# A change to a kernel

A Trainium2 kernel in Tile. Each change is traced through the code before it is run; then its result is given, and at the end why.

## The inputs

From the reference program:

~~~python
D_MODEL = 1024
BATCH = 1
SEQ = 512
DEPTH = 2
GRID_W = 64
CTX_LEN = 256
HEAD_DIM = 64
ATTN_DIM = D_MODEL // 2
N_Q_HEADS = ATTN_DIM // HEAD_DIM
N_KV_HEADS = N_Q_HEADS // 4
Q_PER_KV = N_Q_HEADS // N_KV_HEADS
KV_DIM = N_KV_HEADS * HEAD_DIM
GMLP_DIM = D_MODEL - ATTN_DIM
GMLP_GROUP_DIM = 128
N_GMLP_GROUPS = GMLP_DIM // GMLP_GROUP_DIM
CHUNK = 128
MIX_DIM = ATTN_DIM + GMLP_DIM
IN_DIM = ATTN_DIM + 2 * KV_DIM + 2 * GMLP_DIM
FF_DIM = 4 * D_MODEL
Q_BLOCK = 128
ROPE_THETA = 10000.0
EPS = 1e-6
N_MOD = 6
kernel_name = "hybrid_gmlp_gqa_prefix_dit"
_drawn_inputs = setup_inputs
def setup_inputs(seed: int = 0) -> dict:
    key = jax.random.key(seed)
    ks = jax.random.split(key, 17)
    f32 = jnp.float32
    nrm = lambda k, shape, s: (jax.random.normal(k, shape, f32) * s)
    gain = lambda k, shape: 1.0 + 0.02 * jax.random.normal(k, shape, f32)
    return {
        "x": nrm(ks[0], (BATCH, SEQ, D_MODEL), 1.0),
        "c": nrm(ks[1], (BATCH, D_MODEL), 1.0),
        "ctx": nrm(ks[2], (BATCH, CTX_LEN, D_MODEL), 1.0),
        "c_ctx": nrm(ks[3], (D_MODEL,), 1.0),
        "w_mod": nrm(ks[4], (DEPTH, D_MODEL, N_MOD * D_MODEL), D_MODEL ** -0.5),
        "b_mod": nrm(ks[5], (DEPTH, N_MOD * D_MODEL), 0.02),
        "norm1_g": gain(ks[6], (DEPTH, D_MODEL)),
        "w_in": nrm(ks[7], (DEPTH, D_MODEL, IN_DIM), D_MODEL ** -0.5),
        "q_norm_g": gain(ks[8], (DEPTH, HEAD_DIM)),
        "k_norm_g": gain(ks[9], (DEPTH, HEAD_DIM)),
        "gmlp_norm_g": gain(ks[10], (DEPTH, GMLP_DIM)),
        "w_spatial": nrm(ks[11], (DEPTH, N_GMLP_GROUPS, CHUNK, CHUNK), CHUNK ** -0.5),
        "b_spatial": gain(ks[12], (DEPTH, N_GMLP_GROUPS, CHUNK)),
        "w_out": nrm(ks[13], (DEPTH, MIX_DIM, D_MODEL), MIX_DIM ** -0.5),
        "norm2_g": gain(ks[14], (DEPTH, D_MODEL)),
        "w_ff1": nrm(ks[15], (DEPTH, D_MODEL, FF_DIM), D_MODEL ** -0.5),
        "w_ff2": nrm(ks[16], (DEPTH, FF_DIM, D_MODEL), FF_DIM ** -0.5),
    }
def setup_inputs(seed=0):
    import zlib
    import numpy as np
    out = dict(_drawn_inputs(seed))
    spreads = {}
    factors = {'ctx': 3.367,
     'norm1_g': 4.145,
     'q_norm_g': 8.0,
     'k_norm_g': 8.0,
     'gmlp_norm_g': 7.095,
     'b_spatial': 7.271,
     'norm2_g': 2.863}
    for name, (base, spread) in spreads.items():
        noise = np.random.default_rng([zlib.crc32(name.encode()), seed]).standard_normal(out[name].shape)
        drawn = base * np.exp(spread * noise) if base else spread * noise
        out[name] = __import__('jax').numpy.asarray(drawn.astype(out[name].dtype))
    for name, factor in factors.items():
        out[name] = (out[name] * factor).astype(out[name].dtype)
    return out
~~~

## The kernel

This version passes the check below. Parts that the changes do not touch are left out, as marked.

~~~python
from contextlib import ExitStack, nullcontext
import numpy as np
import concourse.bass as bass
import concourse.tile as tile
from concourse import mybir
from concourse._compat import with_exitstack
F32 = mybir.dt.float32
F32R = mybir.dt.float32r
I32 = mybir.dt.int32
AF = mybir.ActivationFunctionType
ALU = mybir.AluOpType
AX = mybir.AxisListType
D = 1024
KT = 8
SEQ = 512
CTX = 256
T = SEQ + CTX
DEPTH = 2
HD = 64
EPS = 1e-6
GELU_A = 0.044715
GELU_S = GELU_A * float(np.sqrt(2.0 / np.pi))
PK1 = {"c": (0, 8), "cc": (8, 16), "bmod": (16, 112), "ng": (112, 144), "gn": (144, 152), "ident": (152, 280), "sel": (280, 312)}
PK2 = {"qg": (0, 64), "kg": (64, 128), "bs": (128, 640)}
PAR = {"KF": 1, "XO": 1, "MS": 3, "KB": 6, "S0": 200.0, "S2": 1.0, "BK": 1, "CS": 0, "S1": 2400.0, "NS": 2, "CX": 0,
       "FM0": 'DA', "FM1": '', "FC": 7, "MP": [0, 1], "YC": [0, 1], "YK": [0], "RM": {}, "WP": ['out1', 'out0'],
# ... lines 27 to 33 stand in the diff
    return lambda: left.pop()() if left else None
class Flow:
    def __init__(self):
        self.vt = 0.0
        self.todo = []
        self.n = 0
        self.fillers = []
        self.busy = False
    def defer(self, delay, fn):
        self.n += 1
        self.todo.append((self.vt + delay, self.n, fn))
        self.todo.sort(key=lambda e: e[:2])
    def tick(self, ns=0.0):
        self.vt += ns
        if self.busy:
            return
        self.busy = True
        while self.todo and self.todo[0][0] <= self.vt:
            self.todo.pop(0)[2]()
        self.busy = False
    def fill(self, until):
        while self.vt < until:
# ... lines 56 to 58 left out
            else:
                try:
                    if next(self.fillers[0]) == "wait":
# ... lines 62 to 70 left out
    def step(self):
        while self.fillers:
            try:
                if next(self.fillers[0]) != "wait":
# ... lines 75 to 86 left out
EARLY = [f"A{i}" for i in range(7, 3, -1)] + [f"B{i}" for i in range(7)] + ["C0", "C1"] + [f"A{i}" for i in range(7, 3, -1)]
PLAN = (("w0", "w1", "x0", "kv", "A0", "u2", "A1", "A2", "u3", "x1", "B0", "B1", "B2"),
        ("u0", "u3", "A0", "A1", "kv", "u1", "u2", "B0", "B1"))
def block_order():
# ... lines 91 to 93 left out
    for l in range(DEPTH):
# ... lines 95 to 98 left out
        for s in PLAN[l]:
            if s[0] in "uw":
                o.append(("u", l, int(s[1])))
            elif s in ("A0", "B0"):
                o += tok(l, 3 if s == "A0" else 4)
        o += tok(l, 1) + tok(l, 2)
        if l == 0:
            o += mod(4) + mod(5)
            rest = mod(6) + mod(7) + mod(8) + mod(9) + mod(10) + mod(11)
            n = 0
            for c in FILL0:
                if c == "m":
                    o.append(rest.pop(0))
                else:
                    if n % 4 == 0:
                        o.append(("out", 0, 0, n // 4))
                    n += 1
            o += rest
# ... lines 117 to 129 stand in the diff
    nc = tc.nc
    vec, act, pe, pool_e = nc.vector, nc.scalar, nc.tensor, nc.gpsimd
    fl = Flow()
    const = ctx.enter_context(tc.tile_pool(name="const", bufs=1))
    units = ctx.enter_context(tc.tile_pool(name="units", bufs=1))
    ring = ctx.enter_context(tc.tile_pool(name="ring", bufs=1))
    tmp = ctx.enter_context(tc.tile_pool(name="tmp", bufs=1))
    psum = ctx.enter_context(tc.tile_pool(name="psum", bufs=1, space=bass.MemoryType.PSUM))
    seq = [0]
    def nm(s):
        seq[0] += 1
        return f"{s}_{seq[0]}"
    def unit(tag, shape, dt=F32R):
        return units.tile(shape, dt, tag=tag, name=nm(tag))
    def tw(shape, dt=F32):
        return tmp.tile(shape, dt, tag="w", name=nm("w"), bufs=3)
    def tsm(shape, dt=F32):
        return tmp.tile(shape, dt, tag="s", name=nm("s"), bufs=3)
    def tk(shape, dt=F32R):
        return tmp.tile(shape, dt, tag="k", name=nm("k"), bufs=1)
    def small(n, dt=F32, tag="m", bufs=9):
        return tmp.tile([128, n], dt, tag=tag, name=nm(tag), bufs=bufs)
    def pa():
        return psum.tile([128, 1024], F32, tag="a", name=nm("pa"), bufs=2)
    def pb(shape=(128, 512)):
        return psum.tile(list(shape), F32, tag="b", name=nm("pb"), bufs=2)
    def pt(shape=(128, 512)):
        return psum.tile(list(shape), F32, tag="t", name=nm("pt"), bufs=2)
    def mm(out, a, b, start, stop, n):
        pe.matmul(out, a, b, start=start, stop=stop)
        fl.vt += max(n / 2.4, 113.0) + 3.0
    def split(hi, lo, src, eng=None):
        act.copy(hi, src)
        (eng or vec).tensor_tensor(out=lo, in0=src, in1=hi.bitcast(F32), op=ALU.subtract)
    order = block_order()
    dram = {"mod": w_mod, "tok": w_tok, "u": w_u, "out": w_out, "ff1": w_ff1, "ff2": w_ff2}
    state = {"pos": 0, "live": 0, "freed": 0}
    ready = []
    RING = 4
    held = []
    def convert():
# ... lines 171 to 183 stand in the diff
            early = EARLY[state["pos"]] if state["pos"] < len(EARLY) else None
            if early:
                raw = unit(early, [128, 1024], F32)
            elif key[0] == "mod":
                raw = ring.tile([128, 1024], F32, tag="hi", name=nm("hi"), bufs=RING)
            else:
                raw = ring.tile([128, 1024], F32, tag="raw", name=nm("raw"), bufs=2)
            nc.sync.dma_start(raw, src)
            if key[0] == "mod":
                ready.append((key, raw, None))
# ... lines 194 to 215 stand in the diff
    def release(n=1):
        state["freed"] += n
        fl.defer(PAR["REL"], settle)
    def rsqrt(v, n):
        yi = small(n, I32)
        vec.tensor_scalar(yi, v.bitcast(I32), -0.5, 1595932665.0, op0=ALU.mult, op1=ALU.add)
        y = yi.bitcast(F32)
        t, r = small(n), small(n)
        vec.tensor_tensor(out=t, in0=y, in1=y, op=ALU.mult)
        vec.scalar_tensor_tensor(out=t, in0=t, scalar=-0.703952253, in1=v, op0=ALU.mult, op1=ALU.mult)
        vec.scalar_tensor_tensor(out=y, in0=t, scalar=1.681914091, in1=y, op0=ALU.add, op1=ALU.mult)
        vec.tensor_tensor(out=t, in0=y, in1=y, op=ALU.mult)
        vec.tensor_tensor(out=r, in0=t, in1=v, op=ALU.mult)
        vec.tensor_scalar(t, r, 0.375, -1.25, op0=ALU.mult, op1=ALU.add)
        vec.tensor_tensor(out=t, in0=t, in1=r, op=ALU.mult)
        vec.scalar_tensor_tensor(out=y, in0=t, scalar=1.875, in1=y, op0=ALU.add, op1=ALU.mult)
        return y
    c1 = const.tile([128, 312], F32, name="c1")
    nc.sync.dma_start(c1, pk1)
    P1 = lambda k: c1[:, PK1[k][0]:PK1[k][1]]
    ident = P1("ident")
    ones = const.tile([128, 128], F32, name="ones")
    pool_e.memset(ones, 1.0)
    X = [unit(f"X{i}", [128, 2, T], F32) for i in range(4)]
    for i in range(4):
        nc.sync.dma_start(X[i][:, :, 0:SEQ], xT[i][:, :, 0:SEQ])
    xk = lambda k: X[k // 2][:, k % 2, :]
    sc = const.tile([128, 8, 2], F32, name="silu")
    cin = c1[:, 0:16].rearrange("p (c k) -> p k c", c=2)
# ... lines 245 to 251 stand in the diff
    def mod_chunk(l, j, lag=1200.0):
        ps = pb()
        ns = PAR["NS"] if j < 4 else 4
        rows = ns * 32
        for kb in range(4):
            w = take("mod", l, j, kb)[0]
            for k2 in range(2):
                k = kb * 2 + k2
                q = (k % ns) * 32
                pe.matmul(ps[q:q + 32, :], S32[:, k, :], w[:, k2 * 512:(k2 + 1) * 512], start=k < ns, stop=k >= KT - ns)
            fl.vt += 490.0
            if l or j > 3:
                release()
            if kb < 3:
                yield
        tr = (tw if l == 0 and j < 4 else tsm)([128, 512])
        vec.transpose(tr[0:rows], ps[0:rows])
        def fin():
            p4 = pt((128, 4, 2))
            for a in range(4):
                pe.matmul(p4[a * 32:a * 32 + 32], P1("sel")[0:rows], tr[0:rows].rearrange("p (m a i) -> p a m i", m=4, a=4)[:, a, :, 0:2], start=True, stop=True)
# ... lines 273 to 278 left out
    def mod_wide(l):
        raw = tk([128, 2, 512], F32)
# ... lines 281 to 316 left out
    def mod_store(l, j, src):
        b0 = PK1["bmod"][0] + l * 48 + j * 4
        vec.tensor_tensor(out=modT[l][:, j * 4:j * 4 + 4, :], in0=src, in1=c1[:, b0:b0 + 4].unsqueeze(2).broadcast_to([128, 4, 2]), op=ALU.add)
        if j // 2 in (1, 4):
            w, k0 = (0 if j // 2 == 1 else 1), (j % 2) * 4
# ... lines 322 to 331 left out
        for _ in gen:
            fl.tick()
    class Norm:
# ... lines 335 to 338 left out
        def step(self, k):
            off, n = self.off, self.n
# ... lines 341 to 345 left out
            sq = (tw if self is cx and PAR['SQ'] else tsm)([128, n])
# ... lines 347 to 349 left out
        def sums(self, *others):
            every = (self,) + others
            ps = pt()
# ... lines 353 to 371 left out
        def apply(self, h, ks=range(KT), between=None):
            l, w, off, n, cond = self.l, self.w, self.off, self.n, self.cond
            B = lambda k: modT[l][:, w * 24 + k, cond:cond + 1]
            def low(k, t):
                (pool_e if k % 2 < PAR['LP'].get('%d%d%d' % (l, w, off // 256), 0) else vec).scalar_tensor_tensor(out=h[k][:, 1, off:off + n], in0=t, scalar=B(k), in1=h[k][:, 0, off:off + n].bitcast(F32), op0=ALU.add, op1=ALU.subtract)
            last = None
            for k in ks:
# ... lines 379 to 383 left out
                last = (k, t)
# ... lines 385 to 395 left out
    class TokProj:
# ... lines 397 to 401 left out
        def passes(self, k):
            if k // 4 not in self.wb:
                self.wb[k // 4] = take(*self.key, k // 4)
            hi, lo = self.wb[k // 4]
# ... lines 406 to 408 left out
        def bank(self, tp):
            ps = (pt if self.early else pb)((128, 2, 256))
            self.left -= 1
            for t in range(2):
                ts = slice((tp * 2 + t) * 128, (tp * 2 + t + 1) * 128)
                for k in range(KT):
                    for i, (a, b) in enumerate(self.passes(k)(ts)):
                        mm(ps[:, t, :], a, b, k == 0 and i == 0, k == KT - 1 and i == 2, 256)
                    if k % 4 == 3:
                        if self.left == 0 and t == 1:
                            release()
                        fl.tick()
            self.sink(tp, ps)
            fl.tick()
        def wide(self, ks=range(KT)):
            if 0 in ks:
                self.left -= 2
                self.ps = [pa().rearrange("p (t n) -> p t n", t=2) for _ in range(2)]
            for k in ks:
                for t in range(4):
                    ts = slice(t * 128, t * 128 + 128)
                    for i, (a, b) in enumerate(self.passes(k)(ts)):
                        mm(self.ps[t // 2][:, t % 2, 0:256], a, b, k == 0 and i == 0, k == KT - 1 and i == 2, 256)
                fl.tick()
            if KT - 1 in ks:
# ... lines 434 to 442 stand in the diff
    def w8(wb, R):
        whi, wlo = wb
        return [(whi[:, k * 128:k * 128 + 128], wlo[:, k * 128:k * 128 + 128], R[k][:, 0, :], R[k][:, 1, :]) for k in range(KT)]
    def w4(wb, m, R):
        whi, wlo = wb
# ... lines 448 to 459 stand in the diff
            for hf in range(2):
                gb = lambda a: g[:, a, :].unsqueeze(1).broadcast_to([128, 4, 32])
                vec.tensor_tensor(out=G[:, i, 0, :, hf * 32:hf * 32 + 32], in0=cs[:, 0], in1=gb(hf), op=ALU.mult)
# ... lines 463 to 469 stand in the diff
        g0 = PK1["gn"][0] + l * 4
        vec.tensor_scalar_mul(gnh, c1[:, g0:g0 + 4], 0.5)
        return P2, G, ws, gnh
    def layer(l, h, nxt, K, kv=None, kv0=0):
        last = l == DEPTH - 1
        TQ = SEQ if last else T
        NP = TQ // 256
        dense = DENSE[l]
        nd, dn = len(dense), dense[0][1]
        P2, G, ws, gnh = K
        kA = unit("B0", [128, 2, T])
        kB = unit("B1", [128, 2, T])
        V = unit("B2", [128, 6, 2, 128])
        Q = []
        def qk(ps4, tp, nh, which):
            sq = tsm([128, 2, nh, 64])
            act.activation(sq, ps4, AF.Square)
            ss = small(2 * nh)
            vec.tensor_reduce(out=ss.rearrange("p (a b) -> p a b", b=nh), in_=sq, axis=AX.X, op=ALU.add)
            t1 = tw([128, 2, nh, 64])
# ... lines 490 to 554 left out
        U = [unit(f"C{i}", [128, 2, T], F32) for i in range(2)]
        def gelu2(dst, src, shape):
# ... lines 557 to 560 left out
            if dst is None:
                dst = t
# ... lines 563 to 565 left out
        def u_part(m, part):
            off, n = ((0, SEQ), (SEQ, CTX))[part]
            if part == 0:
                upart[m] = take("u", l, m)
            ps = (pt if PAR["BK"] == 2 and m and not part else pb)()[:, 0:n]
# ... lines 571 to 575 left out
        def u_tile(m):
            wb = take("u", l, m)
            ps = pb() if nd == 1 and m < 2 else pa()
# ... lines 579 to 585 left out
        def sink_g(gp):
            def f(tp, ps):
                v = gelu2(None, ps.rearrange("p t n -> p (t n)"), [128, 512])
                st = small(24, tag="bn", bufs=2).rearrange("p (a b) -> p a b", b=6)
# ... lines 590 to 622 left out
        with region('proj%d' % l):
            gproj = {}
            for s in PLAN[l]:
# ... lines 626 to 631 left out
                else:
                    gp = "AB".index(s[0])
                    if s[1] == "0":
                        gproj[gp] = TokProj(l, 3 + gp, h, NP, sink_g(gp))
                    gproj[gp].bank(int(s[1]))
        with region('q%d' % l):
            for g in range(2):
                qp = TokProj(l, 1 + g, h, NP, sink_q(g))
                for tp in range(NP):
                    qp.bank(tp)
        GM = []
        def make_gm():
            for g in range(4):
                gm = unit(f"A{g}", [128, 2, T])
                src = U[g // 2][:, g % 2, 0:TQ]
                act.copy(gm[:, 0, 0:TQ], src)
                (pool_e if g > 1 else vec).tensor_tensor(out=gm[:, 1, 0:TQ], in0=src, in1=gm[:, 0, 0:TQ].bitcast(F32), op=ALU.subtract)
                GM.append(gm)
        def gate(i, m, off, n, src):
            for a, b, cond in ((0, SEQ, 0), (SEQ, T, 1)):
                s, e = max(a, off), min(b, off + n)
# ... lines 653 to 659 stand in the diff
                    yield "wait"
# ... lines 661 to 666 stand in the diff
                        else:
                            if q == 0:
# ... lines 669 to 675 stand in the diff
                            post(m, off)
                        yield
        done = [0, 0]
        def attn_tile(j, blk, hh, qt, st):
            kvh = j // 2
            ctxq = blk == 2
            koff, nk = (SEQ, CTX) if ctxq else (0, T)
            nkt = nk // 128
            qs = slice(blk * 256 + qt * 128, blk * 256 + qt * 128 + 128)
            ps = pa()
            for o in range(0, nk, 512):
                n = min(512, nk - o)
                for i, kk in enumerate((kA, kB)):
                    mm(ps[:, o:o + n], Q[j][:, hh, qs], kk[:, kvh, koff + o:koff + o + n], i == 0, i == 1, n)
            nmx = small(1)
            vec.tensor_reduce(out=nmx, in_=ps[:, 0:nk], axis=AX.X, op=ALU.max, negate=True)
            p = tw([128, nk])
            sm = small(1)
            act.activation(p, ps[:, 0:nk], AF.Exp, bias=nmx, accum_out=sm)
            rv = small(1)
            vec.reciprocal(rv, sm)
            if hh == 0:
                st["rc", qt] = small(128, tag="rc", bufs=4)
            pool_e.tensor_copy(st["rc", qt][:, hh * 64:hh * 64 + 64], rv.broadcast_to([128, 64]))
            def second():
                if qt == 0:
                    st[hh] = (unit(f"A{4 + 2 * hh}", [128, nkt, 256]), unit(f"A{5 + 2 * hh}", [128, nkt, 256]))
                pth, ptl = st[hh]
                d = slice(qt * 128, qt * 128 + 128)
                step = min(3, nkt)
                for k0 in range(0, nkt, step):
                    tp_ = pt()
                    for kt in range(k0, k0 + step):
                        pe.transpose(tp_[:, (kt - k0) * 128:(kt - k0) * 128 + 128], p[:, kt * 128:kt * 128 + 128], ident)
                    src = tp_[:, 0:step * 128].rearrange("p (a b) -> p a b", b=128)
                    act.copy(pth[:, k0:k0 + step, d], src)
                    vec.tensor_tensor(out=ptl[:, k0:k0 + step, d], in0=src, in1=pth[:, k0:k0 + step, d].bitcast(F32), op=ALU.subtract)
                fl.vt += 110.0 * nkt
                if qt == 1:
# ... lines 715 to 722 stand in the diff
                for kt in range(nkt):
                    for s in (pth, ptl):
                        mm(o[:, 0:256], V[:, koff // 128 + kt, kvh, :], s[:, kt, :], n == 0, n == 2 * nkt - 1, 256)
                        n += 1
                if hh == 1:
# ... lines 728 to 734 stand in the diff
                    vec.tensor_tensor(out=mix, in0=o[:, 256:512], in1=mix, op=ALU.mult)
                    b = slice(blk * 256, blk * 256 + 256)
                    split(Q[j][:, 0, b], Q[j][:, 1, b], mix, pool_e if l in PAR['QP'] else vec)
                    done[ctxq] += 1
            fl.defer(PAR["T%d" % l] if not ctxq else PAR["TC"], second)
        def attention(blks, period):
            goal = fl.vt
            for j in range(4):
                for f in turns[0:3 + NP * (1 + j // 2)]:
                    f()
                for blk in blks:
                    st = {}
                    for hh in range(2):
                        for qt in range(2):
                            attn_tile(j, blk, hh, qt, st)
                            fl.tick()
                            if last:
                                goal += period
                                fl.fill(goal)
# ... lines 754 to 769 left out
        if last:
            order2 = ((0, 256, 0), (256, 256, 0))
            gates = [lambda: done[0] == 8] * 2
        else:
            order2 = ((512, 256, 1), (0, 512, 0))
            gates = [lambda: done[1] == 4, lambda: done[0] == 8]
        n2 = {p[0]: Norm(l, 1, *p) for p in order2}
        h2, held = [], []
        def finish2(nr):
            if not h2:
                h2.extend(unit(f"A{k}", [128, 2, T]) for k in range(8))
            nr.finish_later(h2)
        def outpost(m, off):
            nr = n2[off]
            nr.step(m)
            if m == 7:
                if done[0] == 8:
                    finish2(nr)
                else:
                    held.append(nr)
        fl.fillers = [gm_out(), proj4(("out", l, 1), Q, 2, [[p[0:2]] for p in order2], "b", outpost, gates)]
        with region('att%d' % l):
            if not last:
                fl.fillers = [mods((4, 5)), mixed(fl.fillers[0], mods((6, 7, 8, 9, 10, 11))), fl.fillers[1]]
                attention((2,), PAR["PC"])
            attention((0, 1), PAR["P%d" % l])
        with region('aend%d' % l):
            while done[0] < 8:
                fl.fill(fl.vt + 500.0)
# ... lines 799 to 806 stand in the diff
            act.activation(r, src, AF.Relu)
            hi = hd[:, 0, off:off + n]
            lo = hd[:, 1, off:off + n]
            if len(src.shape) == 3:
                hi, lo = (a.rearrange("p (a b) -> p a b", a=src.shape[1]) for a in (hi, lo))
            act.activation(hi, r, AF.Square)
# ... lines 813 to 856 stand in the diff
                if wide is not None:
# ... lines 858 to 867 stand in the diff
                    post = lambda m, off: nc.sync.dma_start(outT[m], xk(m)[:, 0:SEQ])
                elif end:
                    more(96)
                    n1 = {p[0]: Norm(1, 0, *p) for p in ((0, 512, 0), (512, 256, 1))}
                    passes = [[(0, 512)], [(512, 256)]]
                    def post(m, off):
                        nr = n1[off]
                        nr.step(m)
                        if m == 7:
# ... lines 877 to 890 stand in the diff
            with tc.manual_schedule(engines=eng):
                steady(range(PAR["FC"]))
            with region('ffz%d' % l):
                steady(range(PAR["FC"], 8))
        else:
            steady(range(8))
    def start():
        nonlocal held
        for k in range(KT):
# ... lines 900 to 905 left out
        fl.tick(PAR["S2"])
        lat.apply(h0, range(4))
        kv0.passes(0)
        run(mod_chunk(0, 1, PAR["S1"]))
        for k in range(KT if PAR['CL'] == 0 else 0):
# ... lines 911 to 942 left out
    held = None
    cx.bcast()
    cx.apply(h0)
    h1, K1 = [], []
# ... lines 947 to 949 left out
def _layout(x, c, ctx, c_ctx, w_mod, b_mod, norm1_g, w_in, q_norm_g, k_norm_g, gmlp_norm_g, w_spatial, b_spatial,
            w_out, norm2_g, w_ff1, w_ff2):
    A = lambda a: np.asarray(a)
    C = np.ascontiguousarray
    f = np.float32
    L = DEPTH
    o = {}
    xt = np.concatenate([A(x)[0].T, A(ctx)[0].T], axis=1)
    o["xT"] = C(xt.reshape(4, 2, 128, T).transpose(0, 2, 1, 3))
    col = lambda v: A(v).reshape(-1, 128).T
    ng = np.stack([A(norm1_g), A(norm2_g)], 1)
    o["pk1"] = C(np.concatenate([col(A(c)[0]), col(c_ctx), col(b_mod), col(ng), col(gmlp_norm_g), np.eye(128, dtype=f), np.tile(np.eye(32, dtype=f), (4, 1))], axis=1))
    perm = np.arange(64).reshape(2, 2, 16).transpose(1, 0, 2).reshape(64)
    rows = lambda a: np.broadcast_to(a[:, None, :], (L, 128, a.shape[-1]))
    o["pk2"] = C(np.concatenate([rows(A(q_norm_g)[:, perm]), rows(A(k_norm_g)[:, perm]), rows(A(b_spatial).reshape(L, 512))], axis=2))
# ... lines 965 to 967 left out
    ang = np.stack([r[:, None] * inv, cl[:, None] * inv], axis=1).astype(f).reshape(4, 128, 32)
    o["rope"] = C(np.stack([np.cos(ang), np.sin(ang)]).astype(f).transpose(2, 0, 1, 3))
    o["wsT"] = C(A(w_spatial).transpose(0, 3, 1, 2).reshape(L, 128, 512))
    o["w_mod"] = C(A(w_mod).reshape(L, 4, 2, 128, 12, 512).transpose(0, 4, 1, 3, 2, 5).reshape(L, 12, 4, 128, 1024))
    w = A(w_in)
    wq = w[:, :, 0:512].reshape(L, D, 8, 64)[..., perm].reshape(L, D, 512)
    wk = w[:, :, 512:640].reshape(L, D, 2, 64)[..., perm].reshape(L, D, 128)
    wt = np.concatenate([wk, w[:, :, 640:768], wq, w[:, :, 1280:1792]], axis=2)
    o["w_tok"] = C(wt.reshape(L, 2, 4, 128, 5, 256).transpose(0, 4, 1, 3, 2, 5).reshape(L, 5, 2, 128, 1024))
    o["w_u"] = C(w[:, :, 768:1280].reshape(L, 8, 128, 4, 128).transpose(0, 3, 2, 1, 4).reshape(L, 4, 128, 1024))
# ... lines 978 to 989 stand in the diff
        a = lay[name]
        arrays[f"in_{name}"] = a
        args.append(nc.dram_tensor(f"in_{name}", a.shape, mybir.dt.from_np(a.dtype), kind="ExternalInput").ap())
    out = nc.dram_tensor("out_T", (8, 128, SEQ), F32, kind="ExternalOutput").ap()
    with tile.TileContext(nc) as tc:
        trunk(tc, *args, out)
    r = _run(nc, [arrays], core_ids=[0])
    o = np.asarray(r.results[0]["out_T"]).reshape(D, SEQ)
    return np.ascontiguousarray(o.T)[None]
~~~

## The check

Each version is built for the chip and then run in the instruction-level simulator with its race detector on. The run must end, and the outputs must be finite and agree with the reference within bounds. A version can fail by a data race, a semaphore race, a deadlock, NaN or inf, wrong values, a read of memory that it has not written, or a refusal by the build. The simulator fills memory that was never written with NaN and refuses most reads of bytes that still belong to an earlier tile. Tile gives a tile its slot at its first write; tiles of one tag take their slots in the order in which the code first writes them, while other ready work may be reordered; a deadlock over slots is found when the kernel is built.

## Change 1, to the kernel above

~~~diff
--- before.py
+++ after.py
@@ -27,7 +27,7 @@
        "QP": [1], "R1": [1], "R2": [1], "SK": [0], "VG": [], "VL": [0], "LP": {}, "SQ": 0, "CL": 0, "MQ": 0,
        "FG0": [[0, 1], [2, 3]], "FG1": [[0, 1], [2], [3]], "QK0": 10000.0, "QK1": 9300.0, "TURN0": 3600.0,
        "TURN1": 5800.0, "G0": 13600.0, "G1": 22100.0, "T0": 6600.0, "T1": 7000.0, "TC": 1000.0, "PV0": 3100.0,
-       "PV1": 9800.0, "NC": 21600.0, "REL": 4100.0, "NP": 14, "P0": 1600.0, "P1": 3400.0, "PC": 1300.0,
+       "PV1": 9800.0, "NC": 21600.0, "REL": 4100.0, "SW": 9000.0, "NP": 14, "P0": 1600.0, "P1": 3400.0, "PC": 1300.0,
        "N001": 3500.0, "N010": 1800.0, "N011": 2000.0, "N101": 2600.0, "N110": 2000.0, "N111": 3900.0}
 def once(fn):
     left = [fn]
@@ -117,13 +117,11 @@
         else:
             o += [("out", l, 0, nb) for nb in range(4)]
         o += [("out", l, 1, nb) for nb in range(4)]
-        o += [("ff1", l, m) for m in range(4)]
+        o += [("ff1", l, m) for m in (0, 16, 1, 17)]
         for ch in range(8):
-            if ch < 7:
-                o.append(("ff1", l, ch * 4 + 4))
+            if ch:
+                o += [("pair", l, 2 * ch + i) for i in range(2)]
             o += [("ff2", l, ch, nb) for nb in range(4)]
-            if ch < 7:
-                o += [("ff1", l, ch * 4 + 4 + i) for i in range(1, 4)]
     return o
 @with_exitstack
 def trunk(ctx: ExitStack, tc: tile.TileContext, xT, pk1, pk2, rope, wsT, w_mod, w_tok, w_u, w_out, w_ff1, w_ff2, outT):
@@ -171,13 +169,19 @@
         if held:
             split(*held.pop(0))
     def pump():
-        while state["live"] < RING and state["pos"] < len(order):
+        while state["pos"] < len(order):
             key = order[state["pos"]]
             if key == ("ctx",):
                 for i in range(4):
                     nc.sync.dma_start(X[i][:, :, SEQ:T], xT[i][:, :, SEQ:T])
                 state["pos"] += 1
                 continue
+            if key[0] == "pair":
+                if not pump_pair(key):
+                    return
+                continue
+            if state["live"] >= RING:
+                return
             src = dram[key[0]]
             for i in key[1:]:
                 src = src[i]
@@ -194,22 +198,64 @@
                 state["pos"] += 1
                 state["live"] += early is None
                 continue
-            hi = ring.tile([128, 1024], F32R, tag="hi", name=nm("hi"), bufs=RING)
-            lo = ring.tile([128, 1024], F32R, tag="lo", name=nm("lo"), bufs=RING)
+            hi, lo = slot()
             if held is None:
                 split(hi, lo, raw, pool_e if "%s%d" % key[:2] in PAR["WP"] else vec)
             else:
                 held.append((hi, lo, raw))
             ready.append((key, hi, lo))
             state["pos"] += 1
-            state["live"] += 1
+    def slot():
+        state["live"] += 1
+        return (ring.tile([128, 1024], F32R, tag=t, name=nm(t), bufs=RING) for t in ("hi", "lo"))
+    half = {"raw": None, "next": 0.0, "busy": False}
+    def pump_pair(key):
+        _, l, p = key
+        if half["raw"] is None:
+            if state["live"] + 1 > RING or half["busy"]:
+                return False
+            raws = []
+            for m in (p, p + 16):
+                raw = ring.tile([128, 1024], F32, tag="raw", name=nm("raw"), bufs=2)
+                nc.sync.dma_start(raw, w_ff1[l, m])
+                raws.append(raw)
+            ra, rb = raws
+            hi, lo = slot()
+            split(hi, lo, ra)
+            qh, ql = (ring.tile([128, 512], F32R, tag=t, name=nm(t), bufs=1) for t in ("qh", "ql"))
+            split(qh, ql, rb[:, 512:1024])
+            half["busy"] = True
+            a11, a12, a21, a22 = ra[:, 0:512], ra[:, 512:1024], rb[:, 0:512], rb[:, 512:1024]
+            tt = pool_e.tensor_tensor
+            tt(out=a11, in0=a11, in1=a21, op=ALU.subtract)
+            tt(out=a21, in0=a21, in1=a22, op=ALU.add)
+            tt(out=a22, in0=a22, in1=a11, op=ALU.subtract)
+            tt(out=a12, in0=a12, in1=a22, op=ALU.subtract)
+            half["raw"] = (raws, (hi, lo), (qh, ql))
+            half["next"] = fl.vt + PAR["SW"]
+            fl.defer(PAR["SW"], pump)
+        if fl.vt < half["next"] and not half.get("force"):
+            return False
+        if state["live"] + 2 > RING:
+            return False
+        (ra, rb), al, q = half["raw"]
+        be = tuple(slot())
+        split(*be, rb)
+        ga = tuple(slot())
+        split(*ga, ra)
+        half["raw"] = None
+        state["pos"] += 1
+        ready.append((key, (al, q), (be, ga)))
+        return True
     def settle():
         state["live"] -= state["freed"]
         state["freed"] = 0
         pump()
     def take(*key):
         if not ready:
+            half["force"] = True
             settle()
+            half["force"] = False
         k, hi, lo = ready.pop(0)
         assert k == key, (k, key)
         return hi, lo
@@ -245,7 +291,7 @@
     act.activation(sc, cin, AF.Tanh, scale=0.5)
     vec.scalar_tensor_tensor(out=sc, in0=sc, scalar=1.0, in1=cin, op0=ALU.add, op1=ALU.mult)
     vec.tensor_scalar_mul(sc, sc, 0.5)
-    S32 = const.tile([128, 8, 32], F32, name="S32")
+    S32 = unit("H0", [128, 8, 32], F32)
     vec.tensor_copy(S32.rearrange("p k (r c) -> p k r c", c=2), sc.unsqueeze(2).broadcast_to([128, 8, 16, 2]))
     modT = [const.tile([128, 48, 2], F32, name=f"modT{l}") for l in range(DEPTH)]
     Amod = [[const.tile([128, 8, 2], F32, name=f"A{l}{w}") for w in range(2)] for l in range(DEPTH)]
@@ -434,9 +480,9 @@
                 for tp in range(2):
                     self.sink(tp, self.ps[tp][:, :, 0:256])
     DENSE = {0: ((0, 384), (384, 384)), 1: ((0, 512),)}
-    def fm_mms(dst, pairs, off, n):
-        tot, i = 3 * len(pairs), 0
-        for whi, wlo, rhi, rlo in pairs:
+    def fm_mms(dst, pairs, off, n, k0=0, k1=None):
+        tot, i = 3 * len(pairs), 3 * k0
+        for whi, wlo, rhi, rlo in pairs[k0:k1]:
             for a, b in ((whi, rhi), (whi, rlo), (wlo, rhi)):
                 mm(dst, a, b[:, off:off + n], i == 0, i == tot - 1, n)
                 i += 1
@@ -448,12 +494,13 @@
         o = (m % 2) * 128
         return [(whi[:, k * 256 + o:k * 256 + o + 128], wlo[:, k * 256 + o:k * 256 + o + 128], R[k][:, 0, :], R[k][:, 1, :]) for k in range(4)]
     def consts(l):
-        k2 = const.tile([128, 640], F32, tag="k2", name=nm("k2"))
+        kg = unit("H2", [128, 1664], F32)
+        k2 = kg[:, 0:640]
         nc.scalar.dma_start(k2, pk2[l])
         P2 = lambda k: k2[:, PK2[k][0]:PK2[k][1]]
         cs = tw([128, 2, 4, 32])
         nc.scalar.dma_start(cs, rope)
-        G = const.tile([128, 2, 2, 4, 64], F32, tag="G", name=nm("G"))
+        G = kg[:, 640:1664].rearrange("p (a b t d) -> p a b t d", a=2, b=2, t=4)
         for i, nme, s in ((0, "qg", HD ** -0.5), (1, "kg", 1.0)):
             g = P2(nme).rearrange("p (a b) -> p a b", a=2)
             vec.tensor_scalar_mul(g, g, s)
@@ -463,7 +510,7 @@
                 vec.scalar_tensor_tensor(out=G[:, i, 1, :, hf * 32:hf * 32 + 32], in0=cs[:, 1], scalar=(-1.0, 1.0)[hf], in1=gb(1 - hf), op0=ALU.mult, op1=ALU.mult)
         wr = ring.tile([128, 512], F32, tag="raw", name=nm("raw"), bufs=2)
         nc.sync.dma_start(wr, wsT[l])
-        ws = const.tile([128, 2, 512], F32R, tag="ws", name=nm("ws"))
+        ws = unit("H3", [128, 2, 512])
         split(ws[:, 0, :], ws[:, 1, :], wr)
         vec.tensor_scalar_mul(P2("bs"), P2("bs"), 0.5)
         gnh = const.tile([128, 4], F32, tag="gnh", name=nm("gnh"))
@@ -653,7 +700,7 @@
                 if s < e:
                     xs = xk(m)[:, s:e]
                     vec.scalar_tensor_tensor(out=xs, in0=src[:, s - off:e - off], scalar=modT[l][:, i * 8 + m, cond:cond + 1], in1=xs, op0=ALU.mult, op1=ALU.add)
-        def proj4(keys, R, i, passes, bank, post=None, gates=None):
+        def proj4(keys, R, i_, passes, bank, post=None, gates=None, early=False):
             wbs = {}
             for pi, parts in enumerate(passes):
                 while gates and not gates[pi]():
@@ -661,6 +708,23 @@
                 for m in range(8):
                     if m // 2 not in wbs:
                         wbs[m // 2] = take(*keys, m // 2)
+                    if early and m < 2:
+                        if m == 0:
+                            ew = w4(wbs[0], 0, R), w4(wbs[0], 1, R)
+                            ed = [pa() for _ in range(2)] if bank == "a" or len(parts) > 1 else [pa()] * 2
+                            ed = [[ed[i][:, ((q if len(parts) > 1 else i) * 512):][:, 0:p_[1]] for q, p_ in enumerate(parts)] for i in range(2)]
+                            for i in range(2):
+                                for q, (off, n) in enumerate(parts):
+                                    fm_mms(ed[i][q], ew[i], off, n, 0, 2)
+                        for q, (off, n) in enumerate(parts):
+                            fm_mms(ed[m][q], ew[m], off, n, 2, 4)
+                            gate(i_, m, off, n, ed[m][q])
+                            if post:
+                                post(m, off)
+                            if pi == len(passes) - 1 and q == len(parts) - 1 and m % 2:
+                                release()
+                            yield
+                        continue
                     for q, (off, n) in enumerate(parts):
                         if bank == "b":
                             dst = pb()[:, 0:n]
@@ -669,7 +733,7 @@
                                 banks = [pb(), pt()] if m % 3 == 2 else (lambda p: [p[:, 0:512], p[:, 512:1024]])(pa())
                             dst = banks[q][:, 0:n]
                         fm_mms(dst, w4(wbs[m // 2], m, R), off, n)
-                        gate(i, m, off, n, dst)
+                        gate(i_, m, off, n, dst)
                         if pi == len(passes) - 1 and q == len(parts) - 1 and m % 2:
                             release()
                         if post:
@@ -715,8 +779,8 @@
                     fl.defer(PAR["PV%d" % l], third)
             def third():
                 if hh == 0:
-                    st["mix"] = tmp.tile([128, 256], F32, tag="mix", name=nm("mix"), bufs=1)
-                mix = st["mix"]
+                    st["mix"] = unit("H1", [128, 512], F32)
+                mix = st["mix"][:, 0:256]
                 pth, ptl = st[hh]
                 o = pb()
                 n = 0
@@ -728,7 +792,7 @@
                     for q in range(2):
                         pe.matmul(o[:, 256 + q * 128:384 + q * 128], st["rc", q], ident, start=True, stop=True)
                     fl.vt += 220.0
-                t = tmp.tile([64, 256], F32, tag="pv", name=nm("pv"), bufs=1)
+                t = st["mix"][0:64, 256:512]
                 act.copy(t, o[64:128, 0:256])
                 vec.tensor_tensor(out=mix[hh * 64:hh * 64 + 64, :], in0=o[0:64, 0:256], in1=t, op=ALU.add)
                 if hh == 1:
@@ -799,8 +863,11 @@
             for nr in held:
                 finish2(nr)
             fl.run_fillers()
-        hslots = [f"B{i}" for i in range(7)] + ["C0"]
         H = {}
+        hn = TQ // 2
+        def hidden(m):
+            H[m] = unit(f"H{(m % 2) + m // 16 * 2}", [128, 2, T])
+            return H[m]
         def relu2(m, src, off, n):
             hd = H[m]
             r = tw([128] + list(src.shape[1:]))
@@ -813,44 +880,112 @@
             vec.tensor_tensor(out=r, in0=r, in1=r, op=ALU.mult)
             vec.tensor_tensor(out=lo, in0=r, in1=hi.bitcast(F32), op=ALU.subtract)
         def ff1_first():
-            wbs = [take("ff1", l, m) for m in range(4)]
-            for m in range(4):
-                H[m] = unit(hslots[m], [128, 2, T])
+            ms = (0, 16, 1, 17)
+            wbs = [take("ff1", l, m) for m in ms]
+            for m in ms:
+                hidden(m)
             for pi, (off, n, _) in enumerate(order2):
                 ps = [pa() for _ in range(2)]
                 dst = [ps[m // 2][:, (m % 2) * 512:(m % 2) * 512 + n] for m in range(4)]
                 w = [w8(wbs[m], h2) for m in range(4)]
                 seq_ = [(k, m) for k in range(KT) for m in range(4)]
                 if pi:
-                    seq_ = [(k, m) for ms in PAR["FG%d" % l] for k in range(KT) for m in ms]
+                    factors()
+                    seq_ = [(k, m) for ms_ in PAR["FG%d" % l] for k in range(KT) for m in ms_]
                 for k, m in seq_:
                     whi, wlo, rhi, rlo = w[m][k]
                     for i, (a, b) in enumerate(((whi, rhi), (whi, rlo), (wlo, rhi))):
                         mm(dst[m], a, b[:, off:off + n], k == 0 and i == 0, k == KT - 1 and i == 2, n)
                     if k == KT - 1:
-                        relu2(m, dst[m], off, n)
+                        relu2(ms[m], dst[m], off, n)
                         if pi:
                             release()
                     fl.tick()
                 fl.drain()
-        def ff1(m):
-            wb = take("ff1", l, m)
+        TT = []
+        def factors():
+            for k in range(4):
+                hv = []
+                for kk in (k, k + 4):
+                    v = tw([128, TQ])
+                    pool_e.tensor_tensor(out=v, in0=h2[kk][:, 0, 0:TQ].bitcast(F32), in1=h2[kk][:, 1, 0:TQ].bitcast(F32), op=ALU.add)
+                    hv.append(v)
+                b11, b12, b21, b22 = hv[0][:, 0:hn], hv[0][:, hn:TQ], hv[1][:, 0:hn], hv[1][:, hn:TQ]
+                dst = []
+                for i in range(2):
+                    d = unit((f"B{2 * k + i}" if k < 3 or i == 0 else "C0"), [128, 2, 2, 384])
+                    dst += [d[:, 0], d[:, 1]]
+                t = [None] * 4
+                for i, (x, y) in ((0, (b12, b11)), (2, (b22, b12)), (1, (b22, 0)), (3, (b21, 1))):
+                    t[i] = tsm([128, hn])
+                    vec.tensor_tensor(out=t[i], in0=x, in1=t[y] if isinstance(y, int) else y, op=ALU.subtract)
+                    split(dst[i][:, 0, 0:hn], dst[i][:, 1, 0:hn], t[i])
+                TT.append(dst)
+        def put(m, j, sq):
+            hd = H[m]
+            hi, lo = (hd[:, a, j * hn:(j + 1) * hn] for a in range(2))
+            act.copy(hi, sq)
+            vec.tensor_tensor(out=lo, in0=sq, in1=hi.bitcast(F32), op=ALU.subtract)
+        def sqrelu(t):
+            vec.scalar_tensor_tensor(out=t, in0=t, scalar=0.0, in1=t, op0=ALU.max, op1=ALU.mult)
+            return t
+        def product(dst, w, wo, rhs, first, last_):
+            for k in range(4):
+                whi, wlo = (a[:, wo + k * 128:wo + k * 128 + 128] for a in w)
+                rhi, rlo = rhs(k)
+                for i, (a, b) in enumerate(((whi, rhi), (whi, rlo), (wlo, rhi))):
+                    pe.matmul(dst, a, b, start=first and k == 0 and i == 0, stop=last_ and k == 3 and i == 2, skip_group_check=True)
+                    fl.vt += max(hn / 2.4, 113.0) + 3.0
+            fl.tick()
+        def ff1_pair(p):
+            (al, q), (be, ga) = take("pair", l, p)
+            hidden(p)
+            hidden(p + 16)
+            quad = lambda j, n: lambda k: tuple(h2[j * 4 + k][:, a, n * hn:(n + 1) * hn] for a in range(2))
+            tsum = lambda i: lambda k: tuple(TT[k][i][:, a, 0:hn] for a in range(2))
             ps = pa()
-            H[m] = unit(hslots[m % 8], [128, 2, T])
-            for i, (off, n) in enumerate(dense):
-                fm_mms(ps[:, i * 512:i * 512 + n], w8(wb, h2), off, n)
-                if i == nd - 1:
-                    release()
-                fl.tick()
-                if i == 0:
-                    more()
-            src = ps.rearrange("p (a b) -> p a b", a=2)[:, 0:nd, 0:dn] if nd > 1 else ps[:, 0:dn]
-            relu2(m, src, 0, TQ)
+            A, C = ps[:, 0:hn], ps[:, 512:512 + hn]
+            B, E = pb()[:, 0:hn], pt()[:, 0:hn]
+            cc = tw([128, 2, hn])
+            uu = tw([128, 2, hn])
+            c1_, c5 = cc[:, 0], cc[:, 1]
+            U2, U3 = uu[:, 0], uu[:, 1]
+            tt = vec.tensor_tensor
+            product(A, al, 0, quad(0, 0), True, True)
+            act.copy(c1_, A)
+            product(E, q, 0, tsum(3), True, True)
+            half["busy"] = False
+            product(C, be, 0, tsum(0), True, True)
+            act.copy(c5, C)
+            more()
+            product(B, be, 512, tsum(1), True, True)
+            release()
+            tt(out=U2, in0=B, in1=c1_, op=ALU.add)
+            product(A, al, 512, quad(1, 0), False, True)
+            release()
+            r = tsm([128, hn])
+            act.activation(r, A, AF.Relu)
+            hd = H[p]
+            act.activation(hd[:, 0, 0:hn], r, AF.Square)
+            tt(out=r, in0=r, in1=r, op=ALU.mult)
+            tt(out=hd[:, 1, 0:hn], in0=r, in1=hd[:, 0, 0:hn].bitcast(F32), op=ALU.subtract)
+            more()
+            product(B, ga, 0, tsum(2), False, True)
+            tt(out=U3, in0=B, in1=c1_, op=ALU.add)
+            t21 = tsm([128, hn])
+            tt(out=t21, in0=E, in1=U3, op=ALU.add)
+            pool_e.tensor_tensor(out=c5, in0=c5, in1=U3, op=ALU.add)
+            put(p + 16, 0, sqrelu(t21))
+            more()
+            product(C, ga, 512, quad(1, 1), False, True)
+            release()
+            tt(out=U2, in0=C, in1=U2, op=ALU.add)
+            put(p, 1, sqrelu(U2))
+            put(p + 16, 1, sqrelu(c5))
+            more()
         fl.drain()
         with region('ff%d' % l):
             ff1_first()
-        if not last:
-            K1.append(consts(l + 1))
         wide = None if last else mod_wide(l + 1)
         def more(n=1):
             for _ in range(n):
@@ -858,10 +993,10 @@
                     next(wide, None)
         def steady(chs):
             for ch in chs:
-                if ch < 7:
-                    ff1(ch * 4 + 4)
-                    more()
-                R = [H.pop(ch * 4 + kk) for kk in range(4)]
+                if ch:
+                    ff1_pair(2 * ch)
+                    ff1_pair(2 * ch + 1)
+                R = [H.pop(m) for m in (2 * ch, 2 * ch + 16, 2 * ch + 1, 2 * ch + 17)]
                 end = ch == 7
                 passes, post = [list(dense)], None
                 if end and last:
@@ -877,14 +1012,12 @@
                             if not nxt:
                                 nxt.extend(unit(f"A{k}", [128, 2, T]) for k in range(8))
                             nr.finish_later(nxt, None if off == 0 else PAR["NC"])
-                for n, _ in enumerate(proj4(("ff2", l, ch), R, 5, passes, "b" if end else "a", post)):
+                for n, _ in enumerate(proj4(("ff2", l, ch), R, 5, passes, "b" if end else "a", post, early=True)):
                     fl.tick()
                     if n % 2 == 1 and not end:
                         more()
-                if not end:
-                    for i in range(1, 4):
-                        ff1(ch * 4 + 4 + i)
-                        more()
+                if end and not last:
+                    K1.append(consts(l + 1))
         ET = mybir.EngineType
         eng = {"": (), "D": {ET.DVE}, "PD": {ET.PE, ET.DVE}, "P": {ET.PE}, "DQ": {ET.DVE, ET.Pool}, "DA": {ET.DVE, ET.Activation}, "DAG": {ET.DVE, ET.Activation, ET.Pool}, "A": {ET.Activation}, "AG": {ET.Activation, ET.Pool}, "DG": {ET.DVE, ET.Pool}, "G": {ET.Pool}, "PDA":{ET.PE, ET.DVE, ET.Activation}}[PAR["FM%d" % l]]
         if eng:
@@ -978,12 +1111,13 @@
     wo = A(w_out).reshape(L, 2, 4, 128, 4, 256).transpose(0, 1, 4, 3, 2, 5).reshape(L, 2, 4, 128, 1024)
     o["w_out"] = C(wo[:, ::-1])
     o["w_ff1"] = C(A(w_ff1).reshape(L, 8, 128, 32, 128).transpose(0, 3, 2, 1, 4).reshape(L, 32, 128, 1024))
-    o["w_ff2"] = C(A(w_ff2).reshape(L, 8, 4, 128, 4, 256).transpose(0, 1, 4, 3, 2, 5).reshape(L, 8, 4, 128, 1024))
+    hid = [m for ch in range(8) for m in (2 * ch, 2 * ch + 16, 2 * ch + 1, 2 * ch + 17)]
+    o["w_ff2"] = C(A(w_ff2).reshape(L, 32, 128, 4, 256)[:, hid].reshape(L, 8, 4, 128, 4, 256).transpose(0, 1, 4, 3, 2, 5).reshape(L, 8, 4, 128, 1024))
     return o
 def kernel(**inputs):
     import concourse.bacc as _bacc
     from concourse.bass_utils import run_bass_kernel_spmd as _run
-    nc = _bacc.Bacc("TRN2", target_bir_lowering=False, num_devices=1)
+    nc = _bacc.Bacc("TRN2", target_bir_lowering=False, num_devices=1, dynamic_dma_scratch_size=1024)
     lay = _layout(**inputs)
     arrays, args = {}, []
     for name in _ORDER:
~~~

### Trace

1. Hunks in order.
 - `PAR` gains `"SW"`.
 - `block_order` takes ff1 tiles 0, 16, 1, 17, then `("pair", l, 2*ch+i)` entries.
 - `pump`, `slot`, `pump_pair` and `take` change the use of ring tags raw, hi and lo, and add qh and ql with one buffer each.
 - `S32` moves to unit H0, k2 and G to H2, ws to H3, mix and pv to H1.
 - `fm_mms` gains a k range, and `proj4` gains `early`.
 - `hidden`, `factors` and `ff1_pair` replace `ff1` and use PSUM tags a, b and t plus units B0 to B6, C0 and H0 to H3.
 - `consts(l+1)` moves to the end of chunk 7.
 - `w_ff2` is permuted, and the DMA scratch becomes 1024.

2. Is the seven-product algebra right? Write A11, A12 for the low and high k halves of tile p, and A21, A22 for tile p+16. In place: a11 becomes A11-A21 = S3; a21 becomes A21+A22 = S1; a22 becomes A22-S3 = A21+A22-A11 = S2; a12 becomes A12-S2 = S4. So `be` is (S1, S2) from rb and `ga` is (S3, S4) from ra. `al` and `q` are split before the subtractions are written, so they hold A11, A12 and A22. Tile tracks the write-after-read on those raw bytes.

3. The right factors: t[0] = b12-b11 = T1, t[2] = b22-b12 = T3, t[1] = b22-T1 = T2, t[3] = b21-T2 = -T4. The loop order 0, 2, 1, 3 computes t[0] before t[1] and t[1] before t[3]. Products:
 - A = A11·b11; B = S2·T2, later plus S3·T3; C = S1·T1, later plus S4·b22; E = A22·(b21-T2).
 - A + A12·b21 is C11.
 - `U2` = P1+P6 and C+U2 is C12.
 - `U3` = P1+P6+P7, E+U3 is C21, c5+U3 is C22.
 All four are the standard results. `put(p, 1, ...)` goes to columns 384 to 767 in layer 0 and 256 to 511 in layer 1, matching hn = TQ//2.

4. Does PSUM accumulation survive the reads in between? A sits in the first bank of `pa()`, C in the second, B in a pb bank, E in a pt bank. A, B and C each have one start=True product and then start=False; E has one start=True product alone. The Trainium skill's PSUM page says a start clears the whole bank's bits and that `last_mm` has no effect, with a synchronised mid-group read allowed. No second start hits any of these banks while the tile lives, and `skip_group_check=True` covers the reopened groups. The reads `act.copy(c1_, A)` and `tt(out=U2, in0=B...)` are ordered by Tile against the later matmuls.

5. Does `early` in `proj4` clear a neighbour's open group? With two parts there are two `pa()` tiles, part q at q*512, so four banks. With one part and bank "b", `[pa()] * 2` puts i=0 at 0 and i=1 at 512, two banks. With one part and bank "a" they are separate tiles. `fm_mms(..., 0, 2)` runs i = 0..5, start only at 0; `(2, 4)` runs 6..11, stop at 11. No shared bank results.

6. Do hidden rows meet the right weights? R is H[2ch], H[2ch+16], H[2ch+1], H[2ch+17]; `hid` lists the same order per ch and the reshape makes groups of four. For ch=0 that is 0, 16, 1, 17, matching `ms`; for ch=7, 14, 30, 15, 31. Tags H0, H2, H1, H3 are distinct within a chunk. The next chunk's writes come after the whole `proj4` in code, so one buffer each suffices.

7. Ring counts. `pump_pair` takes al (+1), then be and ga (+2). `ff1_pair` releases after be's last product, after al's and after ga's: three. `proj4` releases at each odd m of the last pass: four; the early branch keeps the m=1 release.
 - First pair (p=2): all ff2 tiles of ch 0 are released before `take`, so a forced settle finds live 0, or 1 with al already made; 1+2 is at most 4.
 - p=3: pair 2 has released 3 and `busy` fell after E, so the force succeeds.
 - ch=7, layer 0: two passes hold four ff2 tiles, and no pair follows to hold al. The count fits RING.

8. Raw slots: a pending pair does not advance `pos`, so no other ring load asks for raw between ra/rb and their splits. `consts(l+1)` asks for raw only after chunk 7, with no pair pending. qh and ql are rewritten only once `half["busy"]` is False, after product E was emitted. With DVE and ACT in program order in layer 0, a mid-pair al split waits only on matmuls already emitted, so no cycle shows.

9. tmp slots: tag w has three buffers. `factors` makes two per k; a fourth waits for the first k's subtractions, already in code. tag s: t[3] takes t[0]'s slot after T2 and the split read it, or t[2]'s after its split. In `ff1_pair` cc and uu are two of w and r, t21 two of s. `more()` runs `mod_wide` between; its body is left out, so how many w, b or t tiles it holds across a yield cannot be shown.

10. Are factors built from finished h2? `fl.drain()` comes before `ff1_first` and again at the end of pass 0, and `factors()` runs in pass 1, after both column ranges' writes were emitted. B0 to B6 and C0 held keys, values, Q and U, whose readers precede in code. The factors stay alive to pair 15; layer 1 claims B0 only after that.

11. Lifetimes on H0 to H3. S32 in H0 serves `mod_chunk` for layer 0, whose chunks 4 to 11 are fillers of att0, before `hidden(0)`. If `mod_wide(1)` read S32 after H0 was rewritten, a slot cycle would follow; those lines are left out, and the printed `tk([128, 2, 512], F32)` does not settle it. mix (H1) ends with attention; kg and ws of layer 0 serve the projection and gate stages, before `hidden(16)`. consts(1) writes H2 and H3 after chunk 7's last read of R, and layer 1 uses K1 later.

12. Space in bytes per partition. Added: H0, H1, H3 at 6144 each, H2 at 1664·4 = 6656, qh and ql 4096: 29184. Removed: S32 1024, k2 2560, G 4096, ws 4096, mix 1024, pv 1024: 13824. Net +15360. The scratch falls from the SBUF page's 16 KiB to 1024, giving 15360. Growth is exactly paid. The scratch holds descriptor rings for GpSimd-issued DMAs; printed DMAs all go through sync or scalar.

13. Operands: Pool's `tensor_tensor` calls touch raw tiles, h2, v, c5 and U3, all SBUF. VectorE takes one PSUM input at most: `in0=E, in1=U3`, `in0=C, in1=U2`. All new two-input operands start at partition 0. TT, al, be, ga, q are F32R on both matmul sides. Every new tile is written before read; `d[..., 0:hn]` in layer 1 is read only over 0:256.

14. Precision: sums are formed in fp32 and then split hi/lo with three products, as before; cancellation costs a small factor.

15. Weighing: no printed line gives a fault. The riskiest new access is H0's reuse over S32 while `mod_wide` runs, closed only as far as the printed `mod_chunk` fillers show; next is the exact space balance, closed by `dynamic_dma_scratch_size=1024`. The forecast is a pass, with a slot deadlock as the likeliest alternative.

Verdict before the run: it passes the check (chance of passing: 75 in 100).

### Result

The version passed the check. It also gave the right result on a Trainium2 chip.

## Why change 1 passed

A near version deadlocked:

~~~text
DeadlockException: Deadlock detected!
Tile pa_1022_5079 (needed by I-5080, InstMatmult from kernel.py::159) is waiting for a slot of tag 'a' of pool 'psum' (bufs=2); all of that tag's slots are held by pa_1016_5038, pa_993_4881.
Tile H0_991_4879 (needed by I-4964, InstActivation from kernel.py::954) is waiting for a slot of tag 'H0' of pool 'units' (bufs=1); all of that tag's slots are held by H0_930_4519.
Tile raw_1017_5052 (needed by I-5053, InstDMACopy from kernel.py::197) is waiting for a slot of tag 'raw' of pool 'ring' (bufs=2); all of that tag's slots are held by raw_1008_5012, raw_1011_5018.
[cut]
~~~

From that version to this one (the hunks that bear on the fault; 5 others are left out):

~~~diff
--- before.py
+++ after.py
@@ -120,9 +120,7 @@
         o += [("ff1", l, m) for m in (0, 16, 1, 17)]
         for ch in range(8):
-            if ch < 7:
-                o.append(("pair", l, 2 * ch + 2))
+            if ch:
+                o += [("pair", l, 2 * ch + i) for i in range(2)]
             o += [("ff2", l, ch, nb) for nb in range(4)]
-            if ch < 7:
-                o.append(("pair", l, 2 * ch + 3))
     return o
 @with_exitstack
@@ -979,7 +994,8 @@
         def steady(chs):
             for ch in chs:
-                R = [H.pop(m) for m in (2 * ch, 2 * ch + 1, 2 * ch + 16, 2 * ch + 17)]
-                if ch < 7:
-                    ff1_pair(2 * ch + 2)
+                if ch:
+                    ff1_pair(2 * ch)
+                    ff1_pair(2 * ch + 1)
+                R = [H.pop(m) for m in (2 * ch, 2 * ch + 16, 2 * ch + 1, 2 * ch + 17)]
                 end = ch == 7
                 passes, post = [list(dense)], None
@@ -997,11 +1013,9 @@
                                 nxt.extend(unit(f"A{k}", [128, 2, T]) for k in range(8))
                             nr.finish_later(nxt, None if off == 0 else PAR["NC"])
-                for n, _ in enumerate(proj4(("ff2", l, ch), R, 5, passes, "b" if end else "a", post)):
+                for n, _ in enumerate(proj4(("ff2", l, ch), R, 5, passes, "b" if end else "a", post, early=True)):
                     fl.tick()
                     if n % 2 == 1 and not end:
                         more()
-                if not end:
-                    ff1_pair(2 * ch + 3)
-                elif not last:
+                if end and not last:
                     K1.append(consts(l + 1))
         ET = mybir.EngineType
~~~

The easiest place to break is the single buffer behind each hidden tile: `unit(f"H{(m % 2) + m // 16 * 2}", [128, 2, T])`. Tiles 2ch and 2ch+2 share tag H0, so a new pair may write its H0 tile only after every `proj4` matmul that reads the old chunk's H0 tile.

The passing `steady` calls `ff1_pair(2 * ch)` and `ff1_pair(2 * ch + 1)` before popping R; chunk ch-1's `proj4` has already been written in full.

The near version popped R, then called `ff1_pair(2 * ch + 2)` before `proj4` had read R. The message shows the result: H0_991_4879, needed by activation I-4964, waits for H0_930_4519. pa_993_4881 is likely that pair's `ps`, held because its tail cannot run. pa_1016_5038 is likely a `proj4` tile whose `gate` sits behind the stuck work, under `tc.manual_schedule`. The matmul needing pa_1022_5079 then has no slot, so the reads that would free H0 never finish. The raw wait is likely downstream.

Moving the pairs in `block_order` keeps `take` in step. The rule comes from code and message: with `bufs=1`, the old tile's last reader must not depend on work behind the new tile's first write. The build deadlock gives no program for a chip.

The trace in hindsight. Step 6 decided it: "The next chunk's writes come after the whole `proj4` in code, so one buffer each suffices". That is exactly what the near version broke. Recounted: 29184 added, 13824 removed, net 15360, equal to 16384 less 1024; the ring peaks at 4; seven products and the `hid` order agree. Step 15 ranked H0's reuse over S32 as riskiest, while the near run broke on H0's reuse between chunks. Steps 9 and 11 left `mod_wide` open because its body is not printed; the pass settles that no slot cycle arises there. Step 12's exact fit is settled by the build, and the chip run gave the right result. Step 10 leaned partly on left-out normalisation lines.

To carry over. When a software-pipelined loop reuses one-buffer tags per chunk, check in code order that all readers of the old chunk are written before the producer's first write of the new one. Where they are not, follow whether those readers need PSUM slots that the blocked producer holds.
